# A change to a kernel

A Trainium2 kernel in raw Bass. Each change is traced through the code before it is run; then its result is given, and at the end why.

## The inputs

From the reference program:

~~~python
D_MODEL = 1024
BATCH = 1
SEQ = 512
DEPTH = 2
D_FF = 2816
PLE_DIM = 256
CONV_WIDTH = 3
CONV_CH = 512
S5_CH = 512
S5_GROUP = 16
S5_GROUPS = S5_CH // S5_GROUP
S5_STATE = 64
AB_IN = 3 * CONV_CH + S5_CH
N_HEADS = 8
HEAD_DIM = 128
N_KV_HEADS = 2
IDX_HEADS = 8
IDX_DIM = 64
TOPK_MAX = 256
Q_BLOCK = 128
C_SIZES = (N_HEADS * HEAD_DIM, N_KV_HEADS * HEAD_DIM, N_KV_HEADS * HEAD_DIM,
           IDX_HEADS * IDX_DIM, IDX_DIM, IDX_HEADS)
C_SPLITS = tuple(int(v) for v in np.cumsum(C_SIZES)[:-1])
C_IN = int(sum(C_SIZES))
ROPE_THETA = 500000.0
ROT_FRAC = 4
LN_EPS = 1e-5
DN_ALPHA = (2 * DEPTH) ** 0.25
DN_BETA = (8 * DEPTH) ** -0.25
N_EVEN = (DEPTH + 1) // 2
N_ODD = DEPTH // 2
DEPTH_2 = 1
HEAD_DIM_2 = 64
NSA_HEADS = 8
NSA_KV_HEADS = 2
NSA_GROUP = NSA_HEADS // NSA_KV_HEADS
SWA_HEADS = 8
SWA_KV_HEADS = 2
SWA_GROUP = SWA_HEADS // SWA_KV_HEADS
NSA_WIDTH = NSA_HEADS * HEAD_DIM_2
SWA_WIDTH = SWA_HEADS * HEAD_DIM_2
NSA_KV_WIDTH = NSA_KV_HEADS * HEAD_DIM_2
def setup_inputs(seed=0):
    out = dict(first_inputs(seed))
    for name, value in second_inputs(seed + 1).items():
        if name != "x":
            out[name + "_2"] = value
    return out
def setup_inputs(seed=0):
    import zlib
    import numpy as np
    out = dict(_drawn_inputs(seed))
    spreads = {}
    factors = {'s5_lam_re': 64.0,
     's5_lam_im': 38.648,
     's5_log_dt': 41.992,
     's5_b_re': 33.448,
     's5_b_im': 35.832,
     's5_c_re': 41.648,
     's5_c_im': 30.072,
     's5_b_glu': 8.0,
     'norm_mix_g_2': 4.84,
     'cmp_pos_k_2': 8.0,
     'b_group_2': 26.335,
     'b_expert_2': 30.446,
     'norm_final_g_2': 8.043,
     'cmp_pos_v_2': 6.448,
     'sinks_2': 8.0,
     'norm_ffn_g_2': 6.508}
    for name, (base, spread) in spreads.items():
        noise = np.random.default_rng([zlib.crc32(name.encode()), seed]).standard_normal(out[name].shape)
        drawn = base * np.exp(spread * noise) if base else spread * noise
        out[name] = jnp.asarray(drawn.astype(out[name].dtype))
    for name, factor in factors.items():
        out[name] = (out[name] * factor).astype(out[name].dtype)
    return out
~~~

## The kernel

This version passes the check below. Parts that the changes do not touch are left out, as marked.

~~~python
from contextlib import ExitStack
import numpy as np
import concourse.bass as bass
from concourse import mybir
F32 = mybir.dt.float32
I32 = mybir.dt.int32
U32 = mybir.dt.uint32
ALU = mybir.AluOpType
ACT = mybir.ActivationFunctionType
AX = mybir.AxisListType
P = 128
T = 512
TB = T // P
D = 1024
KD = D // P
DEPTH = 2
FF = 2816
KF = FF // P
# ... lines 19 to 24 left out
HEADS, HD, KVH = 8, 128, 2
IH, ID = 8, 64
TOPK = 128
AQ, AK, AV, AI, AKI, AW = np.cumsum([0, 1024, 256, 256, 512, 64]).tolist()
THETA = 500000.0
LN_EPS, RMS_EPS = 1e-5, 1e-6
ALPHA = float((2 * DEPTH) ** 0.25)
BH, BD = 8, 64
CL, CS, CHID = 32, 16, 256
NCMP = T // CS - CL // CS + 1
# ... lines 35 to 41 stand in the diff
SLOPES = 2.0 ** (-8.0 * np.arange(1, 17) / 16)
SLOPES = np.asarray(SLOPES, np.float32)
PI = float(np.pi)
ROUND = 12582912.0
ROUND13 = 1536.0
TWO_PI_1 = 6.28125
TWO_PI_2 = 0.0019350051879882812
TWO_PI_3 = float(2 * np.pi - TWO_PI_1 - TWO_PI_2)
BLOCK = 16 * P
RING = 6
def dense(name, index, n_rows, col0, n_cols, width=P):
    return [[(name, index, ((k * P, P),), ((col0 + m * width, min(width, n_cols - m * width)),))
             for k in range(n_rows // P)] for m in range(-(-n_cols // width))]
def columns(name, index, n_rows, *segments):
    return [(name, index, ((k * P, P),), tuple(segments)) for k in range(n_rows // P)]
def ffn_pieces(layer, i):
    up = []
    for g, u in zip(dense("ffn_w1", (layer, i), D, 0, FF), dense("ffn_w3", (layer, i), D, 0, FF)):
        up += [g, u]
    return up, dense("ffn_w2", (layer, i), FF, 0, D)
def ple_pieces(layer):
    out = []
    for g, p in zip(dense("ple_w_gate", (layer,), D, 0, D), dense("ple_w_proj", (layer,), PLE, 0, D)):
# ... lines 65 to 71 left out
def weight_plan():
    plan = {}
# ... lines 74 to 76 left out
    plan["ab_out"] = dense("ab_w_out", (0,), 2 * CC, 0, D)
# ... lines 78 to 80 left out
    plan["c_index"] = (dense("c_w_in", (0,), D, AI, IH * ID) +
                       [columns("c_w_in", (0,), D, (AKI, ID), (AKI, ID))])
    plan["c_weight"] = [columns("c_w_in", (0,), D, (AW, IH))]
    plan["c_value"] = [columns("c_w_in", (0,), D, (AV, 256))]
    plan["c_qk"] = dense("c_w_in", (0,), D, AQ, HEADS * HD) + dense("c_w_in", (0,), D, AK, KVH * HD)
    plan["c_out"] = dense("c_w_out", (0,), D, 0, D)
    plan["ffn3_up"], plan["ffn3_down"] = ffn_pieces(1, 1)
    plan["ple1"] = ple_pieces(1)
    w = ("w_in_2", (0,), D)
    plan["b_compress_in"] = [columns(*w, (BKC, P)), columns(*w, (BVC, P))]
    plan["b_compress"] = [[(f"cmp_w1_{c}_2", (0,), ((l * BD, BD), (l * BD, BD)), ((m * P, P),))
                           for l in range(CL)] for c in "kv" for m in range(CHID // P)]
    plan["b_compress_k"] = [[("cmp_w2_k_2", (0,), ((k * P, P),), ((0, BD), (0, BD))) for k in range(CHID // P)]]
    plan["b_compress_v"] = [[("cmp_w2_v_2", (0,), ((k * P, P),), ((0, BD),)) for k in range(CHID // P)]]
    plan["b_value"] = [columns(*w, (BVS, P), (BVW, P), (BVB, P))]
    plan["b_gate"] = [columns(*w, (BG, 24))]
    plan["b_key"] = [columns(*w, (b, P)) for b in (BKS, BKW, BKB)]
    plan["b_query"] = [columns(*w, *head_columns(b, j)) for b in (BQA, BQB) for j in range(4)]
    plan["b_merge"] = []
    for m in range(KD):
        plan["b_merge"] += [columns(*w, (BM + m * P, P)), columns(*w, (BM + D + m * P, P)),
# ... lines 102 to 122 stand in the diff
                if col + n > BLOCK:
                    block, col = block + 1, 0
                places.append((block, col))
                col += n
    return places, block + 1
def small_layout():
# ... lines 129 to 135 stand in the diff
    return at, n
def const_layout():
    at, n = {}, 0
# ... lines 139 to 145 stand in the diff
def constants():
    at, n = const_layout()
    c = np.zeros((P, n), np.float32)
    def put(name, value):
        c[:, at[name][0]:at[name][1]] = value
    p = np.arange(P)[:, None]
    put("ident", np.eye(P))
    put("mean", np.full((P, P), 1.0 / D))
    back = (np.arange(T)[None, :] - (T - P)) - p
    for name, window in (("far_causal", T), ("far_256", 256), ("far_128", 128)):
        put(name, np.where((back <= 0) & (back > -window), back, NEG))
    put("steps", np.arange(T)[None, :])
    for name, rot, period, inv in (("a", HD // 4, HD, "inv_a"), ("i", ID // 4, ID, "inv_i")):
        half = rot // 2
        swap, freq, sign = np.zeros((P, P)), np.zeros((P, 1), np.float32), np.ones((P, 1))
        table = np.float32(THETA) ** (-np.arange(0, rot, 2, dtype=np.float32) / np.float32(rot))
        for base in range(0, P, period):
            for j in range(half):
                swap[base + j + half, base + j] = swap[base + j, base + j + half] = 1
                freq[base + j] = freq[base + j + half] = table[j]
                sign[base + j] = -1
        put(f"swap_{name}", swap)
        put(inv, freq)
        put(f"sgn_{name}", 2 * sign)
    end = np.arange(NCMP) * CS + CL - 1
    far = np.full((P, TB, NCMP + 1), NEG, np.float32)
    see = np.zeros((P, TB, NCMP + 1), np.float32)
    for b in range(TB):
        back = end[None, :] - (b * P + p)
        far[:, b, :NCMP] = np.where(back <= 0, back, NEG)
        see[:, b, :NCMP] = back <= 0
    put("far_cmp", far.reshape(P, -1))
# ... lines 178 to 187 stand in the diff
                self.seen[id(sem)] = value
                self.items.append(["wait", sem, value])
    def last(self):
        if self.items and self.items[-1][0] == "quiet":
            self.items[-1][0] = "signal"
            self.count += 1
        return (self.done, self.count)
    def do(self, instruction, after=(), free=False):
        if self.chained and not free and self.count:
            self.wait((self.done, self.count))
        self.wait(*after)
        self.count += 1
        self.items.append(["signal", instruction, None])
        return (self.done, self.count)
    def quiet(self, instruction, after=()):
        self.wait(*after)
        self.items.append(["quiet", instruction, None])
    def dma(self, instruction, sem, value, after=()):
        self.wait(*after)
# ... lines 207 to 213 stand in the diff
                what(engine).then_inc(self.done, 1)
            elif kind == "quiet":
                what(engine)
            else:
                what(engine).then_inc(arg, 16)
class Slot:
    def __init__(self, ap):
        self.ap, self.free = ap, []
class Ring:
    def __init__(self, aps):
        self.slots, self.n = [Slot(a) for a in aps], 0
    def take(self):
        for _ in self.slots:
            self.n += 1
            slot = self.slots[(self.n - 1) % len(self.slots)]
            if slot.free is not None:
                free, slot.free = slot.free, None
                return slot, free
        raise AssertionError("every slot is held")
def build(nc, io, debug=None):
    ctx = ExitStack()
    with ctx:
        build_in(nc, io, ctx, debug)
def build_in(nc, io, ctx, debug):
    def sbuf(name, n, dt=F32):
        return ctx.enter_context(nc.sbuf_tensor(name, [P, n], dt))
    def sem(name):
        return ctx.enter_context(nc.semaphore(name))
    def chunks(ap, c):
        return ap.rearrange("p (c n) -> p c n", c=c)
# ... lines 244 to 246 left out
    small = sbuf("small", n_small)
    ring = sbuf("ring", RING * BLOCK)
    buf_a = chunks(sbuf("buf_a", KD * T)[:, :], KD)
    buf_b = chunks(sbuf("buf_b", KD * T)[:, :], KD)
    norm = sbuf("norm", 4 * T)
    stat = sbuf("stat", 512)
    area = sbuf("area", 24576)
# ... lines 254 to 259 stand in the diff
    def S(name, a=0, b=None):
        lo, hi = small_at[name]
        return small[:, lo + a:hi if b is None else lo + b]
    def region(lo, n):
        return area[:, lo:lo + n]
    pe = Queue(sem("tensor_done"), False)
    dve = Queue(sem("vector_done"), True)
    act = Queue(sem("scalar_done"), True)
    pool = Queue(sem("pool_done"), True)
    sp = Queue(sem("sync_done"), False)
    block_loaded = [sem(f"block_loaded{i}") for i in range(RING)]
    def tt(q, out, a, b, op, after=(), free=False):
        return q.do(lambda e: e.tensor_tensor(out, a, b, op), after, free)
    def ts(q, out, a, s1, op0, s2=None, op1=None, after=(), free=False):
        if op1 is None:
            return q.do(lambda e: e.tensor_scalar(out, a, s1, None, op0), after, free)
        return q.do(lambda e: e.tensor_scalar(out, a, s1, s2, op0, op1), after, free)
    def stt(out, a, s, b, op0, op1, after=(), free=False):
        return dve.do(lambda e: e.scalar_tensor_tensor(out, a, s, b, op0, op1), after, free)
    def activate(out, a, func, scale=1.0, bias=0.0, accum=None, after=(), free=False):
        return act.do(lambda e: e.activation(out, a, func, bias=bias, scale=scale, accum_out=accum), after, free)
    def copy(q, out, a, after=(), free=False):
        if q is act:
            return activate(out, a, ACT.Copy, after=after, free=free)
        return q.do(lambda e: e.tensor_copy(out, a), after, free)
    def reciprocal(out, a, after=()):
        return dve.do(lambda e: e.reciprocal(out, a), after)
    def reduce(out, a, op, after=()):
        return dve.do(lambda e: e.tensor_reduce(out, a, AX.X, op), after)
    def scan(out, rate, a, after=()):
        return dve.do(lambda e: e.tensor_tensor_scan(out, rate, a, 0.0, ALU.mult, ALU.add), after)
    def memset(ap, value, after=()):
        return dve.do(lambda e: e.memset(ap, value), after)
# ... lines 293 to 298 left out
    def load(q, name, out, src, after=()):
        return q.dma(lambda e: e.dma_start(out, src), sem(name), 16, after)
    plan = weight_plan()
    places, n_blocks = place_pieces(plan)
    stream = {"next": 0, "block": -1}
    def load_block(b, after=()):
        slot = b % RING
        sp.dma(lambda e: e.dma_start(ring[:, slot * BLOCK:(slot + 1) * BLOCK], io["weights"][b]),
               block_loaded[slot], 0, after)
    def take(piece):
        block, col = places[stream["next"]]
        stream["next"] += 1
        if block != stream["block"]:
            if stream["block"] >= 0 and stream["block"] + RING < n_blocks:
                load_block(stream["block"] + RING, [pe.last()])
            stream["block"] = block
            pe.wait((block_loaded[block % RING], 16 * (block // RING + 1)))
        at = (block % RING) * BLOCK + col
        return ring[:, at:at + width_of(piece)]
    def matmul(out, lhsT, rhs, start, stop, after=()):
        pe.quiet(lambda e: e.matmul(out, lhsT, rhs, start=start, stop=stop), after)
    def transpose(out, in_, after=()):
        n = in_.shape[0]
        pe.quiet(lambda e: e.transpose(out, in_, C("ident")[0:n, 0:n]), after)
    def product(pieces, x, after=(), bank=None, start=True, stop=True, n=T):
        if bank is None:
            bank, free = banks.take()
            pe.wait(*free)
        pe.wait(*after)
        for k, piece in enumerate(pieces):
            w = take(piece)
            matmul(bank.ap[0:w.shape[1], 0:n], w, x[k], start and k == 0, stop and k == len(pieces) - 1)
        return bank, pe.last()
    def tokens_product(pieces, x, width, after=()):
        out = []
        for _ in range(TB):
            bank, free = banks.take()
            pe.wait(*free)
            out.append(bank)
        pe.wait(*after)
        for k, piece in enumerate(pieces):
# ... lines 340 to 351 left out
    def column_sums(x, ready):
        bank, free = banks.take()
        pe.wait(*free)
        pe.wait(const_loaded)
# ... lines 356 to 360 left out
        bank.free = [a]
        a = activate(rstd, rstd, ACT.Sqrt, after=[a])
        return reciprocal(rstd, rstd, [a])
    def layer_norm(src, ready, dst, g, b):
        bank, summed = column_sums([src[:, k, :] for k in range(KD)], ready)
        centred, squared = [], []
        sq_bank, free = banks.take()
        pe.wait(*free)
# ... lines 369 to 374 left out
        bank.free = [centred[-1]]
# ... lines 376 to 382 left out
    def rms_norm(src, ready, dst, g):
        bank, free = banks.take()
        pe.wait(*free)
        for k in range(KD):
            slot, free = squares.take()
            done = activate(slot.ap, src[:, k, :], ACT.Square, after=free + [ready[k]])
            matmul(bank.ap, one_over_d, slot.ap, k == 0, k == KD - 1, [done])
            slot.free = [pe.last()]
        r = inverse_root(bank, pe.last(), RMS_EPS)
        return [stt(dst[:, k, :], src[:, k, :], S(g, k, k + 1), rstd, ALU.mult, ALU.mult,
                    after=[r, small_loaded], free=k > 0) for k in range(KD)]
    def ffn(name, h, ready, r, aside=()):
        aside = list(aside)
        hidden = chunks(region(0, KF * T), KF)
        x = [h[:, k, :] for k in range(KD)]
        written = []
        for m in range(KF):
            gate, g_done = product(plan[name + "_up"][2 * m], x, ready)
            up, u_done = product(plan[name + "_up"][2 * m + 1], x)
# ... lines 402 to 418 left out
    def ple(layer, h, ready, r):
# ... lines 420 to 424 left out
        for m in range(KD):
            gate, g_done = product(plan[f"ple{layer}"][2 * m], [h[:, k, :] for k in range(KD)], ready)
# ... lines 427 to 442 left out
    def sin_cos(sin, cos, r, half, double, after=()):
# ... lines 444 to 449 left out
        return stt(sin, sin, double, r, ALU.mult, ALU.mult, after=[c])
# ... lines 451 to 476 left out
        tt(dve, cs, cs, mag, ALU.mult, after=[a])
# ... lines 478 to 497 left out
    b_sems = [sem("b_loaded0"), sem("b_loaded1")]
    s5["b"] = []
    def s5_b(q):
        slot, free = b_slots.take()
        br, bi, fr, fi = (slot.ap[:, i * P:(i + 1) * P] for i in range(4))
        loaded = act.dma(lambda e: e.dma_start(slot.ap[:, 0:2 * P], io["b"][q]), b_sems[q % 2], 16 * (q // 2 + 1), free)
# ... lines 504 to 508 left out
        bank, free = banks.take()
        pe.wait(*free)
        transpose(bank.ap[:, 0:P], fr, [v])
        transpose(bank.ap[:, P:2 * P], fi)
        slot.free = [pe.last()]
        a = copy(act, bt_re[:, q, :], bank.ap[:, 0:P], [pe.last()])
        a = copy(act, bt_im[:, q, :], bank.ap[:, P:2 * P])
        bank.free = [a]
        s5["b"].append(a)
    table_sems = [sem("table_stored0"), sem("table_stored1")]
    tables = Ring([region(top + 2 * T, 2 * T)])
    s5["tables"] = []
    def s5_turn(q):
        slot, free = tables.take()
# ... lines 523 to 531 left out
        stored = act.dma(lambda e: e.dma_start(tables_dram[q], slot.ap), table_sems[n % 2], 16 * (n // 2 + 1), [v])
        slot.free = [stored]
        s5["tables"].append(stored)
    def mixer_ab(h, ready, r):
# ... lines 536 to 542 left out
        zeroed = memset(pad[:, 0:2], 0.0, [pe.last()])
# ... lines 544 to 561 left out
        u_done = []
# ... lines 563 to 567 left out
        turn = Ring([region(spare, 2 * T), region(spare + 2 * T, 2 * T)])
        turn_sems = [sem("turn_loaded0"), sem("turn_loaded1")]
        sets = Ring([(region(4 * KC * T, 5 * T)), region(top, 5 * T)])
        states = Ring([norm[:, 2 * T:4 * T]])
        assert 4 * KC * T + 5 * T <= BASE
        y_done = []
        for ct in range(KC):
            y_bank, free = banks.take()
            pe.wait(*free)
            for q in range(ct * PPC, (ct + 1) * PPC):
                tslot, free = turn.take()
                loaded = act.dma(lambda e, q=q, tslot=tslot: e.dma_start(tslot.ap, tables_dram[q]),
# ... lines 580 to 582 left out
                for w in (bt_re, bt_im):
                    bank, free = banks.take()
                    pe.wait(*free)
# ... lines 586 to 644 left out
    def turn_probabilities(p_ap, n, dst, p_ready, evac):
        bank, free = banks.take()
        pe.wait(*free)
# ... lines 648 to 651 left out
        rows = min(P, n)
        a = copy(evac, dst[0:rows, 0:nch * P], bank.ap[0:rows, 0:nch * P], [pe.last()])
        bank.free = [a]
        return a
    def mixer_c(h, ready, r):
# ... lines 657 to 671 left out
        begin = [pe.last()]
# ... lines 673 to 700 left out
        outs, done = tokens_product(plan["c_weight"][0], x, IH)
# ... lines 702 to 704 left out
        outs, done = tokens_product(plan["c_value"][0], x, 256)
# ... lines 706 to 711 left out
        for b in range(TB):
# ... lines 713 to 717 left out
            for i in range(IH):
                half = slice((i % 2) * ID, (i % 2 + 1) * ID)
# ... lines 720 to 744 left out
        turned = Ring([relus.slots[0].ap, relus.slots[1].ap, rope["i"][0], rope["i"][1]])
        stats = Ring([stat[:, 16 + 4 * i:20 + 4 * i] for i in range(4)])
        scale = float(HD ** -0.5)
        items = [(hd, b) for hd in range(HEADS) for b in range(TB)]
        state, o_ready, o_bank = {}, [], {}
# ... lines 750 to 772 left out
        def attend(i):
# ... lines 774 to 777 left out
            pe.wait(*free)
            act.wait(*free)
            a = turn_probabilities(slot.ap, n, pt.ap, p_ready, act)
            slot.free = [pe.last()]
            if b == 0:
                o_bank[hd], free = banks.take()
                pe.wait(*free)
# ... lines 785 to 800 left out
    def nsa(h, ready, r, r_ready):
# ... lines 802 to 807 left out
        begin = [pe.last()] + r_ready
# ... lines 809 to 811 left out
        gate = chunks(get(TB * 24), TB)
# ... lines 813 to 817 left out
        hid = [[get(2 * NCMP) for _ in range(2)] for _ in range(2)]
# ... lines 819 to 825 left out
        for c in range(2):
            z = memset(blocks, 0.0, [pe.last()] + begin)
            for kv in range(2):
                half = slice(kv * BD, (kv + 1) * BD)
                for l in range(2):
                    src = cmp_in[c][half, l * CS:l * CS + NCMP * CS].rearrange("p (b l) -> p l b", l=CS)
                    dst = blocks[half, l * CS:(l + 1) * CS, kv * NCMP:(kv + 1) * NCMP]
                    pos = S("pos_k" if c == 0 else "pos_v", l * CS, (l + 1) * CS)[half, :]
                    v = tt(dve, dst, src, pos.unsqueeze(2).to_broadcast([BD, CS, NCMP]), ALU.add, after=[cin[c]])
            for m in range(2):
                bank, free = banks.take()
                pe.wait(*free)
# ... lines 838 to 844 left out
        bank, free = banks.take()
# ... lines 846 to 848 left out
        done = pe.last()
        for kv in range(2):
            half = slice(kv * BD, (kv + 1) * BD)
            cmp_ready = copy(dve, kc[half, 0:NCMP], bank.ap[half, kv * NCMP:(kv + 1) * NCMP], [done])
        bank.free = [cmp_ready]
        bank, free = banks.take()
        pe.wait(*free)
# ... lines 856 to 861 left out
        bank.free = [vc_ready]
        outs, done = tokens_product(plan["b_value"][0], x, 384)
# ... lines 864 to 866 left out
        outs, done = tokens_product(plan["b_gate"][0], x, 24)
# ... lines 868 to 883 left out
        turned = Ring([get(T) for _ in range(6)])
# ... lines 885 to 887 left out
        def branches(kind, head, b):
# ... lines 889 to 891 left out
        items = [(kind, j, kv, b) for kind in "ab" for j in range(4) for kv in range(2) for b in range(TB)]
        state, o_ready, o_bank = {}, [], {}
# ... lines 894 to 897 left out
        def scores(i):
            kind, j, kv, b = items[i]
            half = slice(kv * BD, (kv + 1) * BD)
            qq = q[half, j + (4 if kind == "b" else 0), b * P:(b + 1) * P]
            got = []
# ... lines 903 to 909 left out
        def weigh(i):
            kind, j, kv, b = items[i]
            head = j + 4 * kv
            got = []
# ... lines 914 to 945 left out
        def attend(i):
            kind, j, kv, b = items[i]
            rows = slice(kv * BD, (kv + 1) * BD)
            pts = []
            for name, s0, slot, p_ready in state[i]:
                pt, free = turned.take()
                act.wait(*free)
# ... lines 953 to 955 left out
            if b == 0:
                o_bank[kv], free = banks.take()
                pe.wait(*free)
            steps = []
            for name, s0, pt, a in pts:
# ... lines 961 to 963 left out
                for c in range(span(name, s0, b) // P):
                    col = key_of[name] * P + kv * BD
# ... lines 966 to 982 left out
        mix = chunks(get(KD * T), KD)
        tmp = Ring([get(2 * T) for _ in range(2)])
        done_all = [pe.last(), (act.done, act.count), (dve.done, dve.count)]
        mix_ready = []
        for m in range(KD):
            pc = plan["b_merge"][4 * m:4 * m + 4]
            ga, ga_done = product(pc[0], x)
            gb, gb_done = product(pc[1], x)
            pa, pa_done = product(pc[2], [q[:, k, :] for k in range(4)], o_ready)
            pb, pb_done = product(pc[3], [q[:, 4 + k, :] for k in range(4)])
            slot, free = tmp.take()
            t1, t2 = slot.ap[:, 0:T], slot.ap[:, T:2 * T]
            a1 = activate(t1, ga.ap, ACT.Sigmoid, after=[ga_done] + free + done_all)
            a2 = activate(t2, gb.ap, ACT.Sigmoid, after=[gb_done])
# ... lines 997 to 1000 left out
            v = tt(dve, mix[:, m, :], t1, t2, ALU.add, after=done_all)
            slot.free = [v]
            mix_ready.append(v)
        out = []
        for m in range(KD):
            bank, done = product(plan["b_out"][m], [mix[:, k, :] for k in range(KD)], mix_ready)
            v = tt(dve, r[:, m, :], r[:, m, :], bank.ap, ALU.add, after=[done])
# ... lines 1008 to 1020 stand in the diff
            outs[b].free = [v]
        outs, done = tokens_product(plan["router"][1], x, NEXP)
# ... lines 1023 to 1035 stand in the diff
            copy(dve, gi, gidx[:, 0:1])
            v = ts(dve, m, gtop[:, 0:1], -1.0, ALU.mult)
            a = activate(ge, gl[:, 0:NGRP], ACT.Exp, bias=m, accum=gz, after=[v])
            ts(dve, chosen, C("group", 0, NGRP), gi, ALU.is_equal)
            ts(dve, e_in, el[:, 0:EPG], chosen[:, 0:1], ALU.mult)
            for g in range(1, NGRP):
                stt(e_in, el[:, g * EPG:(g + 1) * EPG], chosen[:, g:g + 1], e_in, ALU.mult, ALU.add)
            top_eight(etop, e_in)
            where_eight(eidx, etop, e_in)
            copy(dve, ei, eidx[:, 0:2])
            for i in range(2):
                stt(ei[:, i:i + 1], gi, float(EPG), ei[:, i:i + 1], ALU.mult, ALU.add)
            v = tt(dve, m, etop[:, 1:2], etop[:, 0:1], ALU.subtract, after=[a])
            a = activate(w[:, 1:2], m, ACT.Exp, after=[v])
            ts(dve, m, w[:, 1:2], 1.0, ALU.add, after=[a])
            tt(dve, m, m, gz, ALU.mult)
# ... lines 1052 to 1097 stand in the diff
            t = nc.dram_tensor("dbg_" + name, [P, KD * T], F32, kind="ExternalOutput").ap()
            debug.append("dbg_" + name)
            s = load(pool, "s_dbg_" + name, chunks(t, KD), ap, tokens)
            dumps.append(s)
            for q in (dve, act):
                q.wait(s)
    aside = [s5_factors, s5_c]
    for i in range(0, PAIRS, 2):
        aside.append(lambda i=i: (s5_b(i), s5_b(i + 1)))
    for q in range(PAIRS):
        aside.append(lambda q=q: s5_turn(q))
    r_ready = ffn("ffn0", buf_a, [x_loaded], buf_b, aside)
    h_ready = layer_norm(buf_b, r_ready, buf_a, 0, 0)
    dump("h0", buf_a, h_ready)
    r_ready = mixer_ab(buf_a, h_ready, buf_b)
    h_ready = layer_norm(buf_b, r_ready, buf_a, KD, KD)
    dump("h1", buf_a, h_ready)
    r_ready = ffn("ffn1", buf_a, h_ready, buf_b)
# ... lines 1116 to 1121 stand in the diff
    r_ready = mixer_c(buf_b, h_ready, buf_a)
    h_ready = layer_norm(buf_a, r_ready, buf_b, 4 * KD, 4 * KD)
    dump("h4", buf_b, h_ready)
    r_ready = ffn("ffn3", buf_b, h_ready, buf_a)
    h_ready = layer_norm(buf_a, r_ready, buf_b, 5 * KD, 5 * KD)
    r_ready = ple(1, buf_b, h_ready, buf_a)
    dump("h5", buf_a, r_ready)
    h_ready = rms_norm(buf_a, r_ready, buf_b, "mix_g")
# ... lines 1130 to 1141 stand in the diff
        pe.issue(e)
    @block.vector
    def _(e):
        dve.issue(e)
    @block.scalar
    def _(e):
        act.issue(e)
    @block.gpsimd
    def _(e):
        pool.issue(e)
    @block.sync
    def _(e):
        sp.issue(e)
def pack_weights(inputs):
    plan = weight_plan()
    places, n_blocks = place_pieces(plan)
    out = np.zeros((n_blocks, P, BLOCK), np.float32)
    i = 0
    for products in plan.values():
        for product in products:
            for name, index, rows, cols in product:
                w = inputs[name][index]
                b, c = places[i]
                i += 1
                r = 0
                for r0, nr in rows:
# ... lines 1168 to 1173 left out
def by_chunk(a):
    a = np.asarray(a)
    return a.reshape(-1, P).T
def pack_small(inp):
    at, n = small_layout()
    out = np.zeros((P, n), np.float32)
    def put(name, value):
        out[:, at[name][0]:at[name][1]] = value
    put("ln_g", by_chunk(inp["ln_g"]))
    put("ln_b", by_chunk(inp["ln_b"]))
    put("conv_w", by_chunk(inp["conv_w"][0]))
    put("s5_d", by_chunk(inp["s5_d"][0]))
    put("b_glu", by_chunk(inp["s5_b_glu"][0]))
    put("log_dt", np.repeat(inp["s5_log_dt"][0].reshape(PAIRS, 2, 1), STATES, axis=2).reshape(PAIRS, P).T)
    put("lam_re", inp["s5_lam_re"][0].reshape(PAIRS, P).T)
# ... lines 1189 to 1195 stand in the diff
    put("b_group", np.broadcast_to(inp["b_group_2"][0], (P, NGRP)))
    put("b_expert", np.broadcast_to(inp["b_expert_2"][0], (P, NEXP)))
    return out
def spread_groups(a):
    out = np.zeros((PAIRS, P, P), np.float32)
    for g in range(GROUPS):
        q, half = g // 2, g % 2
        c = GCH * (g % (P // GCH))
        out[q, half * STATES:(half + 1) * STATES, c:c + GCH] = a[g]
    return out
def kernel(**inputs):
    import concourse.bacc as bacc
    from concourse.bass_utils import run_bass_kernel_spmd
    inp = {k: np.asarray(v) for k, v in inputs.items()}
    arrays = {
        "x": np.ascontiguousarray(inp["x"][0].T),
        "p": np.ascontiguousarray(inp["p"][:, 0].transpose(0, 2, 1)),
        "positions": np.ascontiguousarray(np.broadcast_to(inp["positions"][0].astype(np.int32), (P, T))),
# ... lines 1214 to 1219 stand in the diff
    }
# ... lines 1221 to 1227 stand in the diff
~~~

## The check

Each version is built for the chip and then run in the instruction-level simulator with its race detector on. The run must end, and the outputs must be finite and agree with the reference within bounds. A version can fail by a data race, a semaphore race, a deadlock, NaN or inf, wrong values, a read of memory that it has not written, or a refusal by the build. The simulator fills memory that was never written with NaN and refuses most reads of bytes that still belong to an earlier tile.

## Change 1, to the kernel above

~~~diff
--- before.py
+++ after.py
@@ -35,7 +35,7 @@
 (BQA, BKC, BVC, BKS, BVS, BKW, BVW, BG, BQB, BKB, BVB, BM) = np.cumsum(
     [0, 512, 128, 128, 128, 128, 128, 128, 24, 512, 128, 128]).tolist()
 NGRP, EPG, NEXP, EFF = 4, 8, 32, 256
-EXPERTS_AT_ONCE = 4
+SLOTS = 64
 NEG = -1e30
 CAUSAL_FILL = -1e30
 TAKEN = -3e38
@@ -102,21 +102,21 @@
                             pair_rows("w_a_2", (0,), 0)[m], pair_rows("w_b_2", (0,), 0)[m]]
     plan["b_out"] = dense("w_o_2", (0,), D, 0, D)
     plan["router"] = [columns("w_group_2", (0,), D, (0, NGRP)), columns("w_expert_2", (0,), D, (0, NEXP))]
-    for e0 in range(0, NEXP, EXPERTS_AT_ONCE):
+    for e in range(NEXP):
         up = []
-        for e in range(e0, e0 + EXPERTS_AT_ONCE):
-            for g, u in zip(dense("w_gate_e_2", (0, e), D, 0, EFF), dense("w_up_e_2", (0, e), D, 0, EFF)):
-                up += [g, u]
-        plan[f"moe{e0}_up"] = up
-        plan[f"moe{e0}_down"] = [[("w_down_e_2", (0, e), ((k * P, P),), ((m * P, P),))
-                                  for e in range(e0, e0 + EXPERTS_AT_ONCE) for k in range(EFF // P)]
-                                 for m in range(KD)]
+        for g, u in zip(dense("w_gate_e_2", (0, e), D, 0, EFF), dense("w_up_e_2", (0, e), D, 0, EFF)):
+            up += [g, u]
+        plan[f"moe{e}_up"] = up
+        plan[f"moe{e}_down"] = [[("w_down_e_2", (0, e), ((k * P, P),), ((n * T, T),))
+                                 for k in range(EFF // P) for n in range(D // T)]]
     return plan
 def width_of(piece):
     return sum(n for _, n in piece[3])
 def place_pieces(plan):
     places, block, col = [], 0, 0
-    for products in plan.values():
+    for name, products in plan.items():
+        if name.startswith("moe") and col:
+            block, col = block + 1, 0
         for product in products:
             for piece in product:
                 n = width_of(piece)
@@ -129,7 +129,7 @@
     at, n = {}, 0
     for name, width in (("ln_g", DEPTH * 3 * KD), ("ln_b", DEPTH * 3 * KD), ("conv_w", 3 * KC), ("s5_d", KC),
                         ("b_glu", KC), ("log_dt", PAIRS), ("lam_re", PAIRS), ("lam_im", PAIRS),
-                        ("mix_g", KD), ("ffn_g", KD), ("final_g", KD), ("pos_k", CL), ("pos_v", CL),
+                        ("mix_g", KD), ("ffn_g", KD), ("pos_k", CL), ("pos_v", CL),
                         ("sinks", BH), ("b_group", NGRP), ("b_expert", NEXP)):
         at[name] = (n, n + width)
         n += width
@@ -139,7 +139,7 @@
     for name, width in (("ident", P), ("mean", P), ("far_causal", T), ("far_256", T), ("far_128", T),
                         ("steps", T), ("swap_a", P), ("swap_i", P), ("inv_a", 1), ("inv_i", 1),
                         ("sgn_a", 1), ("sgn_i", 1), ("far_cmp", TB * (NCMP + 1)), ("see_cmp", TB * (NCMP + 1)),
-                        ("expert", NEXP), ("group", EPG)):
+                        ("expert", NEXP), ("group", EPG), ("before", P), ("ones", P)):
         at[name] = (n, n + width)
         n += width
     return at, n
@@ -178,10 +178,21 @@
     put("see_cmp", see.reshape(P, -1))
     put("expert", np.arange(NEXP)[None, :])
     put("group", np.arange(EPG)[None, :])
+    put("before", p < np.arange(P)[None, :])
+    put("ones", 1.0)
     return c
 class Queue:
     def __init__(self, done, chained):
         self.done, self.chained, self.count, self.items, self.seen = done, chained, 0, [], {}
+        self.flag, self.branches = None, []
+    def branch(self, flag, state=None):
+        if state is None:
+            self.common, self.flag = self.items, flag
+            state = (self.count, dict(self.seen))
+        self.count, self.seen = state[0], dict(state[1])
+        self.items = []
+        self.branches.append(self.items)
+        return state
     def wait(self, *after):
         for sem, value in after:
             if self.seen.get(id(sem), 0) < value:
@@ -207,7 +218,14 @@
         self.items.append(["dma", instruction, sem])
         return (sem, value)
     def issue(self, engine):
-        for kind, what, arg in self.items:
+        self.issue_items(engine, self.common)
+        flag = engine.value_load(self.flag, min_val=0, max_val=1)
+        with engine.If(flag != 0):
+            self.issue_items(engine, self.branches[0])
+        with engine.Else():
+            self.issue_items(engine, self.branches[1])
+    def issue_items(self, engine, items):
+        for kind, what, arg in items:
             if kind == "wait":
                 engine.wait_ge(what, arg)
             elif kind == "signal":
@@ -254,6 +272,8 @@
     banks = Ring([ctx.enter_context(nc.psum_tensor(f"bank{i}", [P, T], F32))[:, :] for i in range(8)])
     tables_dram = nc.dram_tensor("turn_tables", [PAIRS, P, 2 * T], F32, kind="Internal").ap()
     combine_dram = nc.dram_tensor("combine", [NEXP, T], F32, kind="Internal").ap()
+    slots_in = nc.dram_tensor("slots_in", [NEXP * SLOTS, D], F32, kind="Internal").ap()
+    slots_out = nc.dram_tensor("slots_out", [NEXP * SLOTS, D], F32, kind="Internal").ap()
     def C(name, a=0, b=None):
         lo, hi = const_at[name]
         return const[:, lo + a:hi if b is None else lo + b]
@@ -1008,13 +1028,28 @@
             bank.free = [v]
             out.append(v)
         return out
-    def moe(h, ready, r, r_ready):
+    def turn_tokens(src, b, dst, ready, after):
+        for half in range(2):
+            bank, free = banks.take()
+            pe.wait(*free)
+            for k in range(4):
+                transpose(bank.ap[:, k * P:(k + 1) * P], src[:, 4 * half + k, b * P:(b + 1) * P], ready)
+            q = act if half else dve
+            done = copy(q, dst[:, half * T:(half + 1) * T], bank.ap, [pe.last()] + after)
+            bank.free = [done]
+            yield done
+    def route(h, ready, begin):
         x = [h[:, k, :] for k in range(KD)]
-        begin = [pe.last()] + r_ready
         logit = chunks(region(0, TB * 40), TB)
-        comb = chunks(region(160, TB * NEXP), TB)
-        combT = region(1024, T)
-        v = memset(region(0, TB * 40), -3e38, begin)
+        one = chunks(region(160, 2 * TB * NEXP), 2 * TB)
+        both = chunks(region(416, TB * NEXP), TB)
+        comb = chunks(region(544, TB * NEXP), TB)
+        tmp = region(672, NEXP)
+        weight = stat[:, 64:64 + 2 * TB]
+        slot = stat[:, 72:72 + 2 * TB]
+        slot_i = stat[:, 80:80 + 2 * TB].bitcast(I32)
+        flag = stat[:, 88:89].bitcast(I32)
+        memset(region(0, TB * 40), -3e38, begin)
         outs, done = tokens_product(plan["router"][0], x, NGRP, ready)
         for b in range(TB):
             v = tt(dve, logit[:, b, 0:NGRP], outs[b].ap[:, 0:NGRP], S("b_group"), ALU.add, after=[done])
@@ -1023,13 +1058,13 @@
         for b in range(TB):
             v = tt(dve, logit[:, b, 8:40], outs[b].ap[:, 0:NEXP], S("b_expert"), ALU.add, after=[done])
             outs[b].free = [v]
-        bank, free = banks.take()
-        pe.wait(*free)
+        combs = []
         for b in range(TB):
             gtop, gidx = stat[:, 0:8], stat[:, 8:16].bitcast(U32)
             etop, eidx = stat[:, 16:24], stat[:, 24:32].bitcast(U32)
             gi, ei, chosen, ge, gz, e_in, m, w = (stat[:, 32:33], stat[:, 33:35], stat[:, 40:44], stat[:, 44:48],
-                                                 stat[:, 48:49], stat[:, 56:64], stat[:, 49:50], stat[:, 50:52])
+                                                 stat[:, 48:49], stat[:, 56:64], stat[:, 49:50],
+                                                 weight[:, 2 * b:2 * b + 2])
             gl, el = logit[:, b, 0:8], logit[:, b, 8:40]
             top_eight(gtop, gl)
             where_eight(gidx, gtop, gl)
@@ -1052,46 +1087,184 @@
             reciprocal(m, m)
             copy(dve, w[:, 0:1], m)
             tt(dve, w[:, 1:2], w[:, 1:2], m, ALU.mult)
-            ts(dve, comb[:, b, :], C("expert"), ei[:, 0:1], ALU.is_equal, w[:, 0:1], ALU.mult)
-            slot = region(1024 + T + 32 * b, NEXP)
-            ts(dve, slot, C("expert"), ei[:, 1:2], ALU.is_equal, w[:, 1:2], ALU.mult)
-            v = tt(dve, comb[:, b, :], comb[:, b, :], slot, ALU.add)
-            transpose(bank.ap[0:NEXP, b * P:(b + 1) * P], comb[:, b, :], [v])
+            for i in range(2):
+                ts(dve, one[:, 2 * b + i, :], C("expert"), ei[:, i:i + 1], ALU.is_equal)
+            tt(dve, both[:, b, :], one[:, 2 * b, :], one[:, 2 * b + 1, :], ALU.add)
+            ts(dve, tmp, one[:, 2 * b, :], w[:, 0:1], ALU.mult)
+            v = stt(comb[:, b, :], one[:, 2 * b + 1, :], w[:, 1:2], tmp, ALU.mult, ALU.add)
+            combs.append(v)
+        bank, free = banks.take()
+        pe.wait(*free)
+        for b in range(TB):
+            for c in range(b + 1):
+                matmul(bank.ap[:, b * NEXP:(b + 1) * NEXP], C("before") if c == b else C("ones"), both[:, c, :],
+                       c == 0, c == b, [combs[-1]])
+        for c in range(TB):
+            matmul(bank.ap[:, TB * NEXP:(TB + 1) * NEXP], C("ones"), both[:, c, :], c == 0, c == TB - 1)
+        ranked = pe.last()
+        count = stat[:, 90:91]
+        reduce(count, bank.ap[:, TB * NEXP:(TB + 1) * NEXP], ALU.max, [ranked])
+        flagged = ts(dve, flag, count, float(SLOTS), ALU.is_gt)
+        for b in range(TB):
+            stt(tmp, C("expert"), float(SLOTS), bank.ap[:, b * NEXP:(b + 1) * NEXP], ALU.mult, ALU.add)
+            for i in range(2):
+                tt(dve, one[:, 2 * b + i, :], one[:, 2 * b + i, :], tmp, ALU.mult)
+                reduce(slot[:, 2 * b + i:2 * b + i + 1], one[:, 2 * b + i, :], ALU.add)
+        slotted = copy(dve, slot_i, slot)
+        bank.free = [slotted]
+        return comb, combs[-1], weight, slot_i, slotted, flag, flagged
+    def final_norm(b, xt, ready, gain, gain_loaded):
+        square, s = region(12288, D), stat[:, 92:93]
+        v = activate(square, xt, ACT.Square, accum=s, after=ready)
+        v = ts(dve, s, s, 1.0 / D, ALU.mult, RMS_EPS, ALU.add, after=[v])
+        a = activate(s, s, ACT.Sqrt, after=[v])
+        reciprocal(s, s, [a])
+        v = stt(xt, xt, s, gain, ALU.mult, ALU.mult, after=[gain_loaded])
+        return [v]
+    def store_out(b, xt, ready):
+        return act.dma(lambda e: e.dma_start(io["out"][b * P:(b + 1) * P, :], xt), out_stored, 16 * (b + 1), ready)
+    def moe_all(h, r, comb, comb_ready):
+        x = [h[:, k, :] for k in range(KD)]
+        combT = region(1024, T)
+        bank, free = banks.take()
+        pe.wait(*free)
+        for b in range(TB):
+            transpose(bank.ap[0:NEXP, b * P:(b + 1) * P], comb[:, b, :], [comb_ready])
         a = copy(act, combT[0:NEXP, :], bank.ap[0:NEXP, :], [pe.last()])
         bank.free = [a]
         stored = act.dma(lambda e: e.dma_start(combine_dram, combT[0:NEXP, :]), sem("combine_stored"), 16, [a])
-        hidden = Ring([region(4 * T + i * EXPERTS_AT_ONCE * 2 * T, EXPERTS_AT_ONCE * 2 * T) for i in range(2)])
-        wts = Ring([region(4 * T + 16 * T + i * T, T) for i in range(4)])
+        act.wait(stored)
+        hidden = Ring([region(4 * T + i * 2 * T, 2 * T) for i in range(2)])
+        wts = Ring([region(8 * T + i * T, T) for i in range(4)])
         wsems = [sem(f"combine_loaded{i}") for i in range(4)]
-        last = r_ready
-        for e0 in range(0, NEXP, EXPERTS_AT_ONCE):
+        out = None
+        for e_ in range(NEXP):
             hslot, hfree = hidden.take()
-            hid = chunks(hslot.ap, 2 * EXPERTS_AT_ONCE)
+            hid = chunks(hslot.ap, 2)
+            wt, free = wts.take()
+            loaded = sp.dma(lambda e, e_=e_, wt=wt: e.dma_start(wt.ap, combine_dram[e_:e_ + 1, :].to_broadcast([P, T])),
+                            wsems[e_ % 4], 16 * (e_ // 4 + 1), free + [stored])
             written = []
-            for i in range(EXPERTS_AT_ONCE):
-                e_ = e0 + i
-                wt, free = wts.take()
-                loaded = sp.dma(lambda e, e_=e_, wt=wt: e.dma_start(wt.ap, combine_dram[e_:e_ + 1, :].to_broadcast([P, T])),
-                                wsems[e_ % 4], 16 * (e_ // 4 + 1), free + [stored])
-                for m in range(2):
-                    gate, g_done = product(plan[f"moe{e0}_up"][4 * i + 2 * m], x)
-                    up, u_done = product(plan[f"moe{e0}_up"][4 * i + 2 * m + 1], x)
-                    c = 2 * i + m
-                    a = activate(hid[:, c, :], gate.ap, ACT.Silu, after=[g_done] + hfree)
-                    gate.free = [a]
-                    v = tt(dve, hid[:, c, :], hid[:, c, :], up.ap, ALU.mult, after=[a, u_done])
-                    up.free = [v]
-                    v = tt(pool, hid[:, c, :], hid[:, c, :], wt.ap, ALU.mult, after=[v, loaded])
-                    written.append(v)
-                wt.free = [v]
+            for m in range(2):
+                gate, g_done = product(plan[f"moe{e_}_up"][2 * m], x)
+                up, u_done = product(plan[f"moe{e_}_up"][2 * m + 1], x)
+                a = activate(hid[:, m, :], gate.ap, ACT.Silu, after=[g_done] + hfree)
+                gate.free = [a]
+                v = tt(dve, hid[:, m, :], hid[:, m, :], up.ap, ALU.mult, after=[a, u_done])
+                up.free = [v]
+                v = tt(pool, hid[:, m, :], hid[:, m, :], wt.ap, ALU.mult, after=[v, loaded])
+                written.append(v)
+            wt.free = [v]
+            down = [take(piece) for piece in plan[f"moe{e_}_down"][0]]
+            pe.wait(*written)
             out = []
             for m in range(KD):
-                bank, done = product(plan[f"moe{e0}_down"][m], [hid[:, k, :] for k in range(2 * EXPERTS_AT_ONCE)], written)
-                v = tt(dve, r[:, m, :], r[:, m, :], bank.ap, ALU.add, after=[done])
+                bank, free = banks.take()
+                pe.wait(*free)
+                for k in range(2):
+                    w = down[2 * k + m // 4][:, (m % 4) * P:(m % 4 + 1) * P]
+                    matmul(bank.ap, w, hid[:, k, :], k == 0, k == 1)
+                v = tt(dve, r[:, m, :], r[:, m, :], bank.ap, ALU.add, after=[pe.last()])
                 bank.free = [v]
                 out.append(v)
             hslot.free = [pe.last()]
-        return out
+        for b in range(TB):
+            xt = region(8192 + b * D, D)
+            done = list(turn_tokens(r, b, xt, out, []))
+            store_out(b, xt, final_norm(b, xt, done, gain, gain_loaded))
+    def moe_slots(h, r, weight, slot_i, slotted, ready, r_ready):
+        xrows = [region(2048 + b * D, D) for b in range(TB)]
+        scattered = sem("rows_scattered")
+        for b in range(TB):
+            done = list(turn_tokens(h, b, xrows[b], ready, []))
+            for i in range(2):
+                def scatter(e, b=b, i=i):
+                    return e.indirect_dma_start(out=slots_in, out_offset=bass.IndirectOffsetOnAxis(
+                        ap=slot_i[:, 2 * b + i:2 * b + i + 1], axis=0), in_=xrows[b], in_offset=None)
+                rows = pool.dma(scatter, scattered, 16 * (2 * b + i + 1), done + [slotted, zero_filled])
+        xt = [region(8192 + b * D, D) for b in range(TB)]
+        xt_ready = [list(turn_tokens(r, b, xt[b], r_ready, [])) for b in range(TB)]
+        rows_in = Ring([region(13312 + i * D, D) for i in range(3)])
+        in_sems = [sem(f"rows_in{i}") for i in range(3)]
+        turned = Ring([region(16384 + i * T, T) for i in range(2)])
+        hidden = Ring([region(17408 + i * 256, 2 * SLOTS) for i in range(2)])
+        rows_out = Ring([region(18432 + i * D, D) for i in range(2)])
+        out_sems = [sem(f"rows_out{i}") for i in range(2)]
+        state = {}
+        def bring(e_):
+            slot, free = rows_in.take()
+            loaded = sp.dma(lambda e: e.dma_start(slot.ap[0:SLOTS, :], slots_in[e_ * SLOTS:(e_ + 1) * SLOTS, :]),
+                            in_sems[e_ % 3], 16 * (e_ // 3 + 1), free + [rows])
+            state[e_] = (slot, loaded)
+        def turn(e_):
+            slot, loaded = state[e_]
+            xs, free = turned.take()
+            bank, bfree = banks.take()
+            pe.wait(*bfree)
+            for k in range(KD):
+                transpose(bank.ap[:, k * SLOTS:(k + 1) * SLOTS], slot.ap[0:SLOTS, k * P:(k + 1) * P], [loaded])
+            slot.free = [pe.last()]
+            a = copy(act, xs.ap[:, 0:KD * SLOTS], bank.ap[:, 0:KD * SLOTS], [pe.last()] + free)
+            bank.free = [a]
+            state[e_] = (xs, a)
+        for e_ in range(2):
+            bring(e_)
+        turn(0)
+        stores = []
+        for e_ in range(NEXP):
+            if e_ + 2 < NEXP:
+                bring(e_ + 2)
+            xs, ready_x = state[e_]
+            x = [xs.ap[:, k * SLOTS:(k + 1) * SLOTS] for k in range(KD)]
+            hslot, hfree = hidden.take()
+            written = []
+            for m in range(2):
+                gate, g_done = product(plan[f"moe{e_}_up"][2 * m], x, [ready_x], n=SLOTS)
+                up, u_done = product(plan[f"moe{e_}_up"][2 * m + 1], x, n=SLOTS)
+                hid = hslot.ap[:, m * SLOTS:(m + 1) * SLOTS]
+                a = activate(hid, gate.ap[:, 0:SLOTS], ACT.Silu, after=[g_done] + hfree)
+                gate.free = [a]
+                v = tt(dve, hid, hid, up.ap[:, 0:SLOTS], ALU.mult, after=[a, u_done])
+                up.free = [v]
+                written.append(v)
+            xs.free = [pe.last()]
+            if e_ + 1 < NEXP:
+                turn(e_ + 1)
+            down = [take(piece) for piece in plan[f"moe{e_}_down"][0]]
+            oslot, ofree = rows_out.take()
+            copied = []
+            for n in range(2):
+                bank, free = banks.take()
+                pe.wait(*free)
+                for k in range(2):
+                    matmul(bank.ap[0:SLOTS, :], hslot.ap[:, k * SLOTS:(k + 1) * SLOTS], down[2 * k + n],
+                           k == 0, k == 1, written)
+                v = copy(dve, oslot.ap[0:SLOTS, n * T:(n + 1) * T], bank.ap[0:SLOTS, :], [pe.last()] + ofree)
+                bank.free = [v]
+                copied.append(v)
+            hslot.free = [pe.last()]
+            stored = act.dma(lambda e, e_=e_, oslot=oslot: e.dma_start(slots_out[e_ * SLOTS:(e_ + 1) * SLOTS, :],
+                                                                       oslot.ap[0:SLOTS, :]),
+                             out_sems[e_ % 2], 16 * (e_ // 2 + 1), copied)
+            oslot.free = [stored]
+            stores.append(stored)
+        gathered = [[sem(f"gathered{b}{i}") for i in range(2)] for b in range(TB)]
+        ys = Ring([region(2048 + i * D, D) for i in range(4)])
+        for b in range(TB):
+            got = []
+            for i in range(2):
+                y, free = ys.take()
+                def gather(e, b=b, i=i, y=y):
+                    return e.indirect_dma_start(out=y.ap, out_offset=None, in_=slots_out,
+                                                in_offset=bass.IndirectOffsetOnAxis(
+                                                    ap=slot_i[:, 2 * b + i:2 * b + i + 1], axis=0))
+                loaded = pool.dma(gather, gathered[b][i], 16, free + stores[-2:] + [rows])
+                got.append((y, loaded))
+            for i, (y, loaded) in enumerate(got):
+                w = weight[:, 2 * b + i:2 * b + i + 1]
+                v = stt(xt[b], y.ap, w, xt[b], ALU.mult, ALU.add, after=[loaded] + xt_ready[b])
+                y.free = [v]
+            store_out(b, xt[b], final_norm(b, xt[b], [v], gain, gain_loaded))
     dumps = []
     def dump(name, ap, tokens):
         if debug is not None:
@@ -1116,6 +1289,10 @@
     h_ready = layer_norm(buf_b, r_ready, buf_a, 2 * KD, 2 * KD)
     r_ready = ple(0, buf_a, h_ready, buf_b)
     dump("h2", buf_b, r_ready)
+    zeros = region(20480, D)
+    zeroed = memset(zeros, 0.0)
+    slots_rows = slots_in.rearrange("(n p) d -> p n d", p=P)
+    zero_filled = load(act, "zero_filled", slots_rows, zeros.unsqueeze(1).to_broadcast([P, NEXP * SLOTS // P, D]), [zeroed])
     r_ready = ffn("ffn2", buf_b, r_ready, buf_a)
     h_ready = layer_norm(buf_a, r_ready, buf_b, 3 * KD, 3 * KD)
     dump("h3", buf_b, h_ready)
@@ -1130,12 +1307,27 @@
     r_ready = nsa(buf_b, h_ready, buf_a, r_ready)
     dump("h6", buf_a, r_ready)
     h_ready = rms_norm(buf_a, r_ready, buf_b, "ffn_g")
-    r_ready = moe(buf_b, h_ready, buf_a, r_ready)
-    dump("h7", buf_a, r_ready)
-    h_ready = rms_norm(buf_a, r_ready, buf_b, "final_g")
+    out_stored = sem("out_stored")
+    gain = region(21504, D)
+    gain_loaded = load(act, "gain_loaded", gain, io["gain"], [pe.last()] + r_ready)
+    comb, comb_ready, weight, slot_i, slotted, flag, flagged = route(buf_b, h_ready, [pe.last()] + r_ready)
+    queues = (pe, dve, act, pool, sp)
+    for q in queues:
+        q.wait(flagged)
+    states = [q.branch(flag[0:1, :]) for q in queues]
+    kept = ([list(b.free) for b in banks.slots], banks.n, dict(stream))
+    moe_all(buf_b, buf_a, comb, comb_ready)
+    act.wait((out_stored, 16 * TB))
     assert stream["next"] == len(places)
-    stored = load(act, "out_stored", io["out"].rearrange("(c p) t -> p c t", p=P), buf_b, h_ready)
-    act.wait(stored, *dumps)
+    for q, state in zip(queues, states):
+        q.branch(None, state)
+    for b, free in zip(banks.slots, kept[0]):
+        b.free = free
+    banks.n = kept[1]
+    stream.update(kept[2])
+    moe_slots(buf_b, buf_a, weight, slot_i, slotted, h_ready, r_ready)
+    act.wait((out_stored, 16 * TB))
+    assert stream["next"] == len(places)
     block = ctx.enter_context(nc.Block())
     @block.tensor
     def _(e):
@@ -1189,7 +1381,6 @@
     put("lam_im", inp["s5_lam_im"][0].reshape(PAIRS, P).T)
     put("mix_g", by_chunk(inp["norm_mix_g_2"][0]))
     put("ffn_g", by_chunk(inp["norm_ffn_g_2"][0]))
-    put("final_g", by_chunk(inp["norm_final_g_2"]))
     put("pos_k", np.tile(inp["cmp_pos_k_2"][0].T, (2, 1)))
     put("pos_v", np.tile(inp["cmp_pos_v_2"][0].T, (2, 1)))
     put("sinks", np.broadcast_to(inp["sinks_2"][0], (P, BH)))
@@ -1214,6 +1405,7 @@
         "weights": pack_weights(inp),
         "small": pack_small(inp),
         "const": constants(),
+        "gain": np.ascontiguousarray(np.broadcast_to(inp["norm_final_g_2"], (P, D))),
         "b": np.ascontiguousarray(np.concatenate([spread_groups(inp["s5_b_re"][0]), spread_groups(inp["s5_b_im"][0])], 2)),
         "c_re": np.ascontiguousarray(spread_groups(inp["s5_c_re"][0].transpose(0, 2, 1)).transpose(1, 0, 2)),
         "c_im": np.ascontiguousarray(spread_groups(inp["s5_c_im"][0].transpose(0, 2, 1)).transpose(1, 0, 2)),
@@ -1221,7 +1413,7 @@
     nc = bacc.Bacc("TRN2", target_bir_lowering=False, num_devices=1)
     io = {n: nc.dram_tensor("in_" + n, a.shape, mybir.dt.from_np(a.dtype), kind="ExternalInput").ap()
           for n, a in arrays.items()}
-    io["out"] = nc.dram_tensor("out", [D, T], F32, kind="ExternalOutput").ap()
+    io["out"] = nc.dram_tensor("out", [T, D], F32, kind="ExternalOutput").ap()
     build(nc, io)
     got = run_bass_kernel_spmd(nc, [{"in_" + n: a for n, a in arrays.items()}], core_ids=[0])
-    return np.ascontiguousarray(got.results[0]["out"].T)[None]
+    return got.results[0]["out"][None]
~~~

### Trace

**Step 1. The hunks in order.**
- The constant `SLOTS = 64` replaces `EXPERTS_AT_ONCE`.
- The weight plan becomes one `moe{e}_up` and one `moe{e}_down` per expert. Down pieces are 512 wide, and `place_pieces` opens a new block at each moe entry.
- `small` loses `final_g`; `const` gains `before` and `ones`, 256 columns.
- `Queue` gains `branch`, and `issue` emits common items, `value_load`, `If` and `Else`.
- DRAM tensors `slots_in` and `slots_out`, each [2048, 1024], are new.
- `turn_tokens`, `route`, `final_norm`, `store_out`, `moe_all` and `moe_slots` are new. They touch area 0..20480, stat 0..93, the eight banks and new semaphores.
- `zeros` at area 20480..21504 is memset, and a DMA from it starts before `ffn2`.
- `gain` goes to area 21504..22528, both branches are traced at the end, and `out` becomes [T, D].

**Step 2. Weight placement.** Each expert has 4 up products of 8 pieces of 128, which is 4096 columns or two blocks of 2048. After them `col` is 2048 and nonzero, so `moe{e}_down` opens a block, and 4 x 512 fills it exactly. The next expert opens another. The down list is k outer, n inner, so `down[2 * k + n]` and `down[2 * k + m // 4]` pick the right pieces. All four sit in one block, so taking them before the matmuls cannot release their ring slot. The next `take` reloads that slot only after `pe.last()`.

**Step 3. Space.** Printed tensors: ring 49152, two buffers 32768, norm 8192, stat 2048, area 98304, together 190464 bytes. Const is 3116 columns, 12464 bytes, giving 202928, and `small` adds a little over 1 KiB. The Trainium skill's SBUF page gives about 208 KiB usable, 212992 bytes. The margin is above 5 KiB on the printed allocations; lines 244 to 246 are left out.

**Step 4. Branch bookkeeping.** Could the second branch inherit counts from the first? `branch(None, state)` restores `count` and `seen`. Bank free lists, `banks.n` and `stream` come back from `kept`. Route ends its matmuls with `ranked = pe.last()`, so no common quiet item needs a later promotion. Every queue executes `q.wait(flagged)` before `value_load`, so the flag bytes at stat 88 are written first. Only one branch increments `out_stored`, by 64 in all, and `16 * TB` is 64.

**Step 5. Route arithmetic.** `before[p, i]` is 1 for p < i, and `lhsT.T @ rhs` gives the count of earlier tokens in the block. For b = 3 the matmuls are c = 0, 1, 2 with `ones` and c = 3 with `before`. Does the start flag of a later group destroy an earlier one? The groups are sequential, and the PSUM page says `first_mm` clears bits, not data. The completed columns 0..160 therefore stay valid. `tmp` is expert * 64 + rank, masked by `one` and summed, so slots are integers up to 2047. The flag is count > 64, so the slot branch never runs past 64 rows. Each `stt` has one PSUM input, which is legal.

**Step 6. Stat and route regions.** logit is 0..160, one 160..416, both 416..544, comb 544..672, tmp 672..704. weight, slot, slot_i, flag, count and s occupy stat 64..72, 72..80, 80..88, 88, 90 and 92. They are disjoint from the older scratch of `route`, which ends at 64.

**Step 7. Scatter.** The eight scatters share `scattered`. The DMA page warns about intermediate values on a shared semaphore. `bring` and the gathers wait on `rows`, the last value, 128, which needs all eight. Each scatter waits for its copies, `slotted` and `zero_filled`. The destination indices of one scatter are unique.

**Step 8. Expert loop.** Trip 0: bring(0), bring(1), turn(0), then bring(2). Trip 1: bring(3) takes rows_in slot 0, whose free came from turn(0). A middle trip e = 15 brings 17 into slot 2, freed by turn(14). Trip 31 brings and turns nothing. `turned` slots are freed by `xs.free` before reuse two experts later. Stores e and e + 2 share a semaphore, but the copies of e + 2 wait for store e through `ofree`, so `stores[-2:]` at 256 each covers all 32. Gathers overwrite 2048..6144 only after `rows`. These chains close.

**Step 9. Final norm.** Can `s` at stat 92 be rewritten by the next block while the scaling still reads it? In `moe_slots` the next square waits on the vector's weighted sum. In `moe_all` it waits on a vector copy. Both follow the previous `stt` on the chained vector queue. The square at 12288..13312 lies above `xt`, and `gain_loaded` is waited on.

**Step 10. The zero fill.** The lines are `zeros = region(20480, D)`, `zeroed = memset(zeros, 0.0)` and the ACT `load` named `zero_filled`. The memset follows the vector chain. The DMA then reads area 20480..21504 for 16 row groups, 8 MiB of destination. Who waits for `zero_filled` before those source bytes are reused? Its only waiter is the scatter in `moe_slots`. `ffn2` uses 0..11264 for its hidden rows, below the source. Then `mixer_c` and `nsa` allocate from the same `area`, and neither receives the token. The DMA page makes the full semaphore increment the evidence of completion.

**Step 11. Does later work reach 20480?** The allocators of `mixer_c` and most of `nsa` are left out. Printed `nsa` parts give turned 3072, mix 4096 and tmp 2048, 9216 together. q holds eight chunks of 512, 4096, and keys 1536, values 1536, cmp_in about 1024 and blocks 1984 follow from their uses. That is about 19400 before probability slots and hidden rows. Crossing 20480 is therefore likely, though no printed line proves it. No wait on `zero_filled` would stand between the DMA's read and such a write from vector or ACT. In elapsed time the DMA would probably be finished, but no wait on `zero_filled` says so.

**Step 12. Weighing.** The arithmetic, both branches, the placement and the rings close. The open place is the source of `zero_filled`, held across two mixers, neither of which waits on it. A race there would be met in `mixer_c` or `nsa`, before the new experts run. If the mixers stay below 20480, the riskiest new access is the gather from `slots_out`, closed by `free + stores[-2:] + [rows]`. The forecast leans narrowly to a data race on area 20480..21504, with the unseen allocators as the main doubt.

Verdict before the run: it fails with a data race (chance of passing: 49 in 100).

### Result

The version passed the check.

## Why change 1 passed

A near version failed with a data race:

~~~text
RaceCondition: Single-core race (core 0)
WRITE(ring) without proper synchronization with prior op READ(ring) which is PE instruction #4524, but this WRITE is only synchronized with PE instructions through #4523. The current op is SDMA packets on HWDGE queue of SP (qSPDynamicHW) engines 0,1,2,3,4,5,6,7,8,9,10,11,12,13,14,15 (#211 on engine 0).
Prior Instruction I-7942 :  PE Matmult wait:S[vector_done]>=2143 out=[dt.float32@bank1_set:[[512, 64], [1, 512]]] in=[dt.float32@ring_set+8576:[[12288, 128], [1, 512]], dt.float32@area_set+17408:[[24576, 128], [1, 64]]] start_tensor_calc=True stop_tensor_calc=False tile_size=(128, 64) tile_position=(0, 0) 
[cut]
~~~

From that version to this one:

~~~diff
--- before.py
+++ after.py
@@ -115,5 +115,7 @@
 def place_pieces(plan):
     places, block, col = [], 0, 0
-    for products in plan.values():
+    for name, products in plan.items():
+        if name.startswith("moe") and col:
+            block, col = block + 1, 0
         for product in products:
             for piece in product:
~~~

The place most easily broken is `down = [take(piece) for piece in plan[f"moe{e_}_down"][0]]`. It takes all four down pieces before any matmul reads one. When `take` crosses a block it calls `load_block(stream["block"] + RING, [pe.last()])`, and `pe.last()` covers only matmuls already issued. The code's rule is therefore that the four pieces must share one block.

`if name.startswith("moe") and col:` ensures it. The up pieces fill 4 x 8 x 128 = 4096 columns, two whole blocks. The down pieces fill 4 x 512 = 2048, one whole block. The slot is released only at a later take, after the down matmuls.

The near version lacks that line. Its message names a PE read of `ring_set+8576`, 512 wide, with stationary data at `area_set+17408`, the first `hidden` slot. Since 8576 - 4 x 2048 = 384, the piece starts at column 384 of slot 4. Start true and stop false mean k = 0, so it is `down[0]` or `down[1]`. It cannot be `down[1]`, which would start at column 0 of a new block or at 512 or later, so it is `down[0]`. Pieces at 384, 896 and 1408 fit, but 1920 + 512 exceeds 2048, so the fourth take moves on and refills slot 4. That DMA waits through PE #4523, while the read is #4524.

The trace in hindsight. Step 2 reached the deciding line and closed it correctly: "All four sit in one block". The forecast went wrong in steps 11 and 12.

Step 10 is right that only the scatter waits on `zero_filled`, but a missing wait is a race only if some later access writes the source bytes without being ordered after the DMA's read. Step 11 called crossing 20480 "likely" by adding `turned`, `mix` and `tmp` to every earlier buffer, which assumes all are live side by side. The printed `done_all = [pe.last(), (act.done, act.count), (dve.done, dve.count)]`, awaited before the first writes to `tmp` and `mix`, points to reused space, so the total of about 19400 likely counts the same columns twice. The step itself admitted that no printed line showed a write there.

The passing run reported no race on those bytes; that settles nothing about the chip. The other recounted totals hold: 3116 const columns, 202928 bytes, and 256 on each store semaphore.

To carry over. When a change takes several pieces from a streamed ring before issuing their reads, check that no block boundary falls between those takes, because the refill waits only for reads already issued. Before calling a missing wait on a DMA's source in SBUF a race, find a printed access that touches the same bytes.
